# A change to a kernel

A Trainium2 kernel in Tile. Each change is traced through the code before it is run; then its result is given, and at the end why.

## The reference

~~~python
import math
import jax, jax.numpy as jnp
from jax import lax
import numpy as np
D_MODEL = 1024
BATCH = 1
SEQ = 1024
DEPTH = 2
N_A_LAYERS = DEPTH // 2
N_B_LAYERS = DEPTH - N_A_LAYERS
CONV_WIDTH = D_MODEL
CONV_KERNEL = 31
N_HEADS = D_MODEL // 128
HEAD_DIM = 64
V_DIM = 2 * HEAD_DIM
ATTN_WIDTH = N_HEADS * V_DIM
Q_BLOCK = 128
EPS = 1e-6
kernel_name = "yoco_conformer_diffattn_hybrid"
def _rms_norm(x, g):
    xf = x.astype(jnp.float32)
    y = xf * lax.rsqrt(jnp.mean(xf * xf, axis=-1, keepdims=True) + EPS)
    return (y * g.astype(jnp.float32)).astype(x.dtype)
def _layer_norm(x, g, b):
    xf = x.astype(jnp.float32)
    mu = jnp.mean(xf, axis=-1, keepdims=True)
    var = jnp.mean(jnp.square(xf - mu), axis=-1, keepdims=True)
    y = (xf - mu) * lax.rsqrt(var + EPS)
    return (y * g.astype(jnp.float32) + b.astype(jnp.float32)).astype(x.dtype)
def _alibi_slopes():
    i = jnp.arange(1, N_HEADS + 1, dtype=jnp.float32)
    return jnp.exp2(-8.0 * i / N_HEADS)
def _causal_depthwise_conv(u, w, b):
    k = w[:, None, :].astype(u.dtype)
    y = lax.conv_general_dilated(u, k, window_strides=(1,), padding=[(CONV_KERNEL - 1, 0)],
                                 dimension_numbers=("NWC", "WIO", "NWC"),
                                 feature_group_count=u.shape[-1])
    return y + b.astype(u.dtype)
def _conformer_conv_layer(x, g_pre, w_in, w_dw, b_dw, ln_g, ln_b, w_out, g_post):
    h = _rms_norm(x, g_pre)
    u = h @ w_in
    a, b, z = jnp.split(u, 3, axis=-1)
    c = a * jax.nn.sigmoid(b)
    c = _causal_depthwise_conv(c, w_dw, b_dw)
    c = jax.nn.silu(_layer_norm(c, ln_g, ln_b))
    y = (c * jax.nn.silu(z)) @ w_out
    return x + _rms_norm(y, g_post)
def _diff_attention(q, k, v, lam):
    bsz, seq = q.shape[0], q.shape[1]
    nblk = seq // Q_BLOCK
    qb = q.reshape(bsz, nblk, Q_BLOCK, N_HEADS, 2, HEAD_DIM).transpose(1, 0, 2, 3, 4, 5)
    slopes = _alibi_slopes()
    kpos = jnp.arange(seq)
    scale = HEAD_DIM ** -0.5
    def one_block(args):
        qi, blk = args
        qpos = blk * Q_BLOCK + jnp.arange(Q_BLOCK)
        dist = (qpos[:, None] - kpos[None, :]).astype(jnp.float32)
        bias = jnp.where(dist[None] >= 0, -slopes[:, None, None] * dist[None], -jnp.inf)
        s = jnp.einsum("bqhcd,bkhcd->bhcqk", qi, k, preferred_element_type=jnp.float32)
        p = jax.nn.softmax(s * scale + bias[None, :, None], axis=-1)
        attn = p[:, :, 0] - lam * p[:, :, 1]
        return jnp.einsum("bhqk,bkhe->bqhe", attn.astype(v.dtype), v)
    out = lax.map(one_block, (qb, jnp.arange(nblk)))
    return out.transpose(1, 0, 2, 3, 4).reshape(bsz, seq, N_HEADS, V_DIM)
def _diff_attn_layer(x, k, v, layer_idx, g_pre, w_in, lam_p, g_sub, w_out, g_post):
    bsz, seq = x.shape[0], x.shape[1]
    h = _rms_norm(x, g_pre)
    u = h @ w_in
    q = u[..., :2 * N_HEADS * HEAD_DIM].reshape(bsz, seq, N_HEADS, 2, HEAD_DIM)
    z = u[..., 2 * N_HEADS * HEAD_DIM:]
    lam_init = 0.8 - 0.6 * math.exp(-0.3 * layer_idx)
    lp = lam_p.astype(jnp.float32)
    lam = jnp.exp(jnp.sum(lp[0] * lp[1])) - jnp.exp(jnp.sum(lp[2] * lp[3])) + lam_init
    o = _diff_attention(q, k, v, lam)
    o = _rms_norm(o, g_sub) * (1.0 - lam_init)
    o = o.reshape(bsz, seq, ATTN_WIDTH).astype(x.dtype)
    y = (o * jax.nn.silu(z)) @ w_out
    return x + _rms_norm(y, g_post)
def setup_inputs(seed: int = 0) -> dict:
    key = jax.random.key(seed)
    ks = jax.random.split(key, 20)
    D, E, K = D_MODEL, CONV_WIDTH, CONV_KERNEL
    nA, nB = N_A_LAYERS, N_B_LAYERS
    nrm = lambda k, shape, fan: jax.random.normal(k, shape, jnp.float32) * fan ** -0.5
    gain = lambda k, shape: 1.0 + 0.02 * jax.random.normal(k, shape, jnp.float32)
    kv_cols = 2 * N_HEADS * HEAD_DIM + ATTN_WIDTH
    q_cols = 2 * N_HEADS * HEAD_DIM + ATTN_WIDTH
    return {
        "x": jax.random.normal(ks[0], (BATCH, SEQ, D), jnp.float32),
        "a_g_pre": gain(ks[1], (nA, D)),
        "a_w_in": nrm(ks[2], (nA, D, 3 * E), D),
        "a_w_dw": nrm(ks[3], (nA, K, E), K),
        "a_b_dw": 0.02 * jax.random.normal(ks[4], (nA, E), jnp.float32),
        "a_ln_g": gain(ks[5], (nA, E)),
        "a_ln_b": 0.02 * jax.random.normal(ks[6], (nA, E), jnp.float32),
        "a_w_out": nrm(ks[7], (nA, E, D), E),
        "a_g_post": gain(ks[8], (nA, D)),
        "kv_g": gain(ks[9], (D,)),
        "w_kv": nrm(ks[10], (D, kv_cols), D),
        "b_g_pre": gain(ks[11], (nB, D)),
        "b_w_in": nrm(ks[12], (nB, D, q_cols), D),
        "b_lambda": 0.1 * jax.random.normal(ks[13], (nB, 4, HEAD_DIM), jnp.float32),
        "b_g_sub": gain(ks[14], (nB, V_DIM)),
        "b_w_out": nrm(ks[15], (nB, ATTN_WIDTH, D), ATTN_WIDTH),
        "b_g_post": gain(ks[16], (nB, D)),
    }
def reference(x, a_g_pre, a_w_in, a_w_dw, a_b_dw, a_ln_g, a_ln_b, a_w_out, a_g_post,
              kv_g, w_kv, b_g_pre, b_w_in, b_lambda, b_g_sub, b_w_out, b_g_post):
    bsz, seq = x.shape[0], x.shape[1]
    k = v = None
    for l in range(DEPTH):
        if l < N_A_LAYERS:
            x = _conformer_conv_layer(x, a_g_pre[l], a_w_in[l], a_w_dw[l], a_b_dw[l],
                                      a_ln_g[l], a_ln_b[l], a_w_out[l], a_g_post[l])
        else:
            if l == N_A_LAYERS:
                kvh = _rms_norm(x, kv_g) @ w_kv
                k = kvh[..., :2 * N_HEADS * HEAD_DIM].reshape(bsz, seq, N_HEADS, 2, HEAD_DIM)
                v = kvh[..., 2 * N_HEADS * HEAD_DIM:].reshape(bsz, seq, N_HEADS, V_DIM)
            j = l - N_A_LAYERS
            x = _diff_attn_layer(x, k, v, l + 1, b_g_pre[j], b_w_in[j], b_lambda[j],
                                 b_g_sub[j], b_w_out[j], b_g_post[j])
    return x
_drawn_inputs = setup_inputs
def setup_inputs(seed=0):
    import zlib
    import numpy as np
    out = dict(_drawn_inputs(seed))
    spreads = {}
    factors = {'a_g_post': 2.894,
     'kv_g': 3.344,
     'b_g_pre': 3.347,
     'b_lambda': 5.146,
     'b_g_sub': 4.995,
     'b_g_post': 4.947}
    for name, (base, spread) in spreads.items():
        noise = np.random.default_rng([zlib.crc32(name.encode()), seed]).standard_normal(out[name].shape)
        drawn = base * np.exp(spread * noise) if base else spread * noise
        out[name] = __import__('jax').numpy.asarray(drawn.astype(out[name].dtype))
    for name, factor in factors.items():
        out[name] = (out[name] * factor).astype(out[name].dtype)
    return out
~~~

## The kernel

This version passes the check below. Parts that the changes do not touch are left out, as marked.

~~~python
import math
from contextlib import ExitStack
import concourse.bass as bass
import concourse.tile as tile
from concourse import mybir
from concourse.masks import make_identity
from concourse._compat import with_exitstack
F32 = mybir.dt.float32
F32R = mybir.dt.float32r
I32 = mybir.dt.int32
AF = mybir.ActivationFunctionType
ALU = mybir.AluOpType
AX = mybir.AxisListType
PSUM = bass.MemoryType.PSUM
DRAM = bass.MemoryType.DRAM
P = 128
S = 1024
D = 1024
# ... lines 19 to 35 stand in the diff
    def __init__(self, shape, tag=None, phys=None):
        self.shape, self.tag, self.phys = list(shape), tag, phys
        self.lane = None
        self.hist, self.ops, self.left, self.ends = [], set(), 0, {}
    def __getitem__(self, idx):
        idx = idx if isinstance(idx, tuple) else (idx,)
        box = []
        for i, n in enumerate(self.shape):
            s = idx[i] if i < len(idx) else slice(None)
            if isinstance(s, int):
                box.append((s, s + 1))
            else:
                box.append((s.start or 0, n if s.stop is None else s.stop))
        return View(self, box, [lambda ap: ap[idx]],
                    not all(isinstance(s, slice) for s in idx))
    def all(self):
        return self[tuple(slice(None) for _ in self.shape)]
    def ap(self):
        if self.phys is not None:
            return self.phys
        n = math.prod(self.shape[1:])
        ap = self.tag.phys[self.slot][:, :n]
        if len(self.shape) > 2:
            names = "abcde"[: len(self.shape) - 1]
            ap = ap.rearrange(f"p ({' '.join(names)}) -> p {' '.join(names)}",
                              **dict(zip(names, self.shape[1:])))
        return ap
class View:
    def __init__(self, buf, box, steps, _=False):
        self.buf, self.box, self.steps = buf, box, steps
    def _then(self, fn):
        return View(self.buf, self.box, self.steps + [fn])
    def rearrange(self, pat, **kw):
        return self._then(lambda ap: ap.rearrange(pat, **kw))
    def bitcast(self, dt):
        return self._then(lambda ap: ap.bitcast(dt))
# ... lines 72 to 85 left out
    def __init__(self, name, width, bufs, epoch, dtype=F32, space=None):
        self.name, self.width, self.bufs, self.epoch = name, width, bufs, epoch
        self.dtype, self.space = dtype, space
        self.count, self.next = {}, {}
        self.slots = [({}, i) for i in range(bufs)]
        self.phys = None
# ... lines 92 to 102 left out
TUNE = dict(LOOK=0.14, BG=31502, FS=45301, FS0=1201, CS=86770, EV=157158, WT=0.609, CV0=46679,
# ... lines 104 to 176 left out
class Plan:
    def __init__(self, nc):
        self.nc, self.ops, self.tags, self.shift = nc, [], {}, 0
        self.lane, self.gate, self.floor, self.early, self.label = "A", None, 0, False, ""
    def tag(self, name, width, bufs, epoch=None, dtype=F32, space=None):
        self.tags[name] = Tag(name, width, bufs, epoch, dtype, space)
    def tile(self, tag, *shape, lane=None):
        t = self.tags[tag]
        b = Buf([P, *shape], tag=t)
        b.lane = lane or self.lane
        assert math.prod(shape) <= t.width, (tag, shape)
        return b
    def op(self, alts, fn, reads, writes, nbytes=0, gate=None):
        o = Op()
        o.seq = len(self.ops)
        o.shift, o.floor, o.label = self.shift, self.floor, self.label
        o.alts, o.fn, o.args, o.bytes = alts, fn, (reads, writes), nbytes
        o.early = self.early
        o.deps, o.users, o.allocs, o.bufs, o.table, o.soft, o.cols = set(), [], [], set(), None, set(), 128
        if gate is not None:
            o.deps.add(gate)
        for w, views in ((False, reads), (True, writes)):
            for v in views:
# ... lines 200 to 212 left out
                keep = []
# ... lines 214 to 225 left out
    def schedule(self):
# ... lines 227 to 229 left out
        dma = 0.0
# ... lines 231 to 283 left out
        done, order = 0, []
        while done < len(self.ops):
            best = None
            for e in engines:
# ... lines 288 to 309 left out
                if pick is not None:
# ... lines 311 to 314 left out
                    if rush:
                        s, _, pick = min(rush, key=lambda x: x[:2])
# ... lines 317 to 338 left out
            if e == "SP":
                dma = max(s + cost + 650.0, dma) + o.bytes / 360.0
# ... lines 341 to 370 left out
    def emit(self, tc, outer):
# ... lines 372 to 377 left out
        def open_pools(epoch, stack):
            for space in (None, PSUM):
                ts = [t for t in self.tags.values() if t.epoch == epoch and t.space == space]
# ... lines 381 to 385 left out
                for t in ts:
                    t.phys = [pool.tile([P, t.width], t.dtype, name=f"{t.name}_{i}")
# ... lines 388 to 409 left out
    def mm(self, out, pairs, start, stop, cost, gate=None, cols=None):
        k = len(pairs)
        def fn(e, r, w):
            for i in range(k):
                e.matmul(w[0], lhsT=r[2 * i], rhs=r[2 * i + 1], start=start and i == 0,
                         stop=stop and i == k - 1)
        flat = [x for p in pairs for x in p]
        cols = cols or sum(math.prod(b - a for a, b in (y.box if isinstance(y, View) else ((0, P), (0, 1)))[1:])
                   for _, y in pairs)
        out = View(out.buf, out.buf.all().box, out.steps)
        o = self.op([("PE", cost)], fn, flat, [out], 0, gate)
        o.cols = cols * (1 if cost < 400 * k or cols < 200 else 4)
        return o
    def act(self, out, src, func, scale=1.0, bias=0.0, accum=None, psum=False):
        aps = [x for x in (scale, bias) if not isinstance(x, float)]
        cost = 0.833 * out.n + (51 if psum else 93) + 93 * len(aps) + (93 if accum else 0)
        def fn(e, r, w):
            kw = {}
            rest = r[1:]
            kw["scale"] = scale if isinstance(scale, float) else rest.pop(0)
            if not (isinstance(bias, float) and bias == 0.0):
                kw["bias"] = bias if isinstance(bias, float) else rest.pop(0)
            if accum is not None:
                kw["accum_out"] = w[1]
            e.activation(w[0], r[0], func, **kw)
        o = self.op([("ACT", cost)], fn, [src, *aps], [out] + ([accum] if accum else []))
        o.table = {AF.Exp: "exp", AF.Silu: "silu"}.get(func)
        return o
    def copy(self, out, src, psum=False, engines=("ACT",)):
        n = out.n
        cost = {"ACT": 0.833 * n + (51 if psum else 93),
                "DVE": n / (0.96 if psum else 1.92) + 69}
        def fn(e, r, w):
            (e.copy if hasattr(e, "activation") else e.tensor_copy)(w[0], r[0])
        return self.op([(e, cost[e]) for e in engines], fn, [src], [out])
    def tt(self, out, a, b, alu, engines=("DVE",), pool=2.1):
        n = out.n
        cost = {"DVE": n / 0.96 + 69, "POOL": pool * n + 150}
        return self.op([(e, cost[e]) for e in engines],
                lambda e, r, w: e.tensor_tensor(w[0], r[0], r[1], alu), [a, b], [out])
    def ts(self, out, a, s1, s2, o1, o2, fast=False):
        cost = out.n / (1.92 if fast else 0.96) + 69
        sc = [s for s in (s1, s2) if s is not None and not isinstance(s, (int, float))]
        def fn(e, r, w):
            rest = r[1:]
            v = [x if x is None or isinstance(x, (int, float)) else rest.pop(0)
                 for x in (s1, s2)]
            if o2 is None:
                e.tensor_scalar(w[0], r[0], v[0], None, o1)
            else:
                e.tensor_scalar(w[0], r[0], v[0], v[1], o1, o2)
        return self.op([("DVE", cost + 60 * len(sc))], fn, [a, *sc], [out])
    def stt(self, out, a, s, b, o1, o2):
        imm = isinstance(s, float)
        def fn(e, r, w):
            e.scalar_tensor_tensor(w[0], r[0], s if imm else r[2], r[1], o1, o2)
        return self.op([("DVE", out.n / 0.96 + (69 if imm else 129))], fn,
                [a, b] + ([] if imm else [s]), [out])
    def dma(self, out, src, nbytes, gate=None):
# ... lines 469 to 475 stand in the diff
    R = Plan(nc)
    x1_d = Buf([2, P, NT, TH], phys=dr.tile([2, P, NT, TH], F32, name="x1_d"))
# ... lines 478 to 485 stand in the diff
    ones_r = cst.tile([P, P], F32R, name="ones_r")
    nc.vector.tensor_copy(ones_r, ident)
    make_identity(nc, ident)
    warm = cst.tile([P, 1], F32, name="warm")
    nc.vector.memset(warm, 0.0)
    nc.scalar.activation(warm, warm, AF.Exp)
    col_d = cst.tile([P, 1], F32, name="col_d")
    nc.gpsimd.memset(col_d, 1.0 / D)
    col_e = cst.tile([P, 1], F32, name="col_e")
    nc.gpsimd.memset(col_e, 1.0 / P)
    pr = cst.tile([P, C_END], F32, name="pr")
    pr = Buf([P, C_END], phys=pr)
    rn = [Buf([P, TH], phys=cst.tile([P, TH], F32, name=f"rn{t}")) for t in range(2)]
    rt = [Buf([P, 4], phys=cst.tile([P, 4], F32, name=f"rt{t}")) for t in range(2)]
    act = [Buf([P, NT, 2, TH], phys=cst.tile([P, NT, 2, TH], F32R, name=f"act{t}"))
           for t in range(2)]
    R.tag("wraw", 1024, 2)
    R.tag("whl", 2048, 3, dtype=F32R)
    R.tag("tmp", TH, 5)
    R.tag("sm", 4, 24)
    R.tag("sm8", NT, 2)
# ... lines 507 to 526 stand in the diff
        R.tag("vt" + x, 1024, 2 * w - (w == 2), ep, dtype=F32R)
        R.tag("e" + x, w * TH, 5, ep)
        R.tag("at" + x, 1280, w, ep, dtype=F32R)
        R.tag("fx" + x, 1024, 1, ep, dtype=F32R)
        R.tag("dist" + x, w * TH, 1, ep)
        R.tag("og" + x, TH, 2, ep)
# ... lines 533 to 559 stand in the diff
            R.dma(raw[:, ks], src.rearrange("p (k c) -> p k c", c=w)[:, ks], 4 * P * S // parts,
# ... lines 561 to 569 stand in the diff
        cost = 3 * (MM5 if n == TH else MM2)
        for k in range(NT):
            R.mm(out, [(hl[:, w, k, :], a[:, k, x, n0 : n0 + n]) for w, x in THREE],
                 k == 0, k == NT - 1, cost, gate)
    def split(dst, k, src, lo=EITHER):
        R.copy(dst[:, k, 0, :], src)
        R.tt(dst[:, k, 1, :], src, f(dst[:, k, 0, :]), ALU.subtract, lo)
    def rsqrt(v, n, r=None):
        hv, w = (R.tile("sm", n) for _ in range(2))
        r = r or R.tile("sm", n)
        vi, ri = v.all().bitcast(I32), r.all().bitcast(I32)
        R.ts(ri, vi, 1, None, ALU.logical_shift_right, None)
        R.ts(hv.all(), v.all(), -0.5, None, ALU.mult, None)
        R.ts(ri, ri, -1, RSQRT_MAGIC, ALU.mult, ALU.add)
        for _ in range(3):
            R.tt(w.all(), r.all(), r.all(), ALU.mult)
            R.tt(w.all(), w.all(), hv.all(), ALU.mult)
            R.stt(r.all(), w.all(), 1.5, r.all(), ALU.add, ALU.mult)
        return r
    def col_sums(a, colw, tag="o", lane=None):
        m = R.tile(tag, 4, lane=lane)
# ... lines 591 to 593 left out
    def spread(r, dgtag, tag, lane=None):
        cf = R.tile("cf", 2, 4, lane=lane)
        R.copy(cf[:, 0], r, engines=("DVE",))
        R.tt(cf[:, 1], r, f(cf[:, 0]), ALU.subtract)
        dg = R.tile(dgtag, 2, 4, P, lane=lane)
        R.tt(dg.all().rearrange("p x a b -> p (x a) b"),
             ident.unsqueeze(1).to_broadcast([P, 8, P]),
             f(cf.all()).rearrange("p x a -> p (x a)").bc(2, [P, 8, P]), ALU.mult, EITHER)
        rb = R.tile(tag, TH, lane=lane)
        R.mm(rb.all(), [(ones_r, dg[:, x].rearrange("p a b -> p (a b)")) for x in range(2)],
             True, True, 2 * MM5)
        return rb
    def rstd_bc(acc, dgtag, tag, out=None, rcol=None):
        v = R.tile("sm", 4)
        R.ts(v.all(), col_sums(acc, col_d, tag, "S").all(), EPS, None, ALU.add, None)
        rb = spread(rsqrt(v, 4, rcol).all(), dgtag, tag, "S")
        if out is None:
            return rb.all()
        R.copy(out.all(), rb.all(), psum=True)
        return out.all()
    big = ("big0", "big1")
    stat = (("dg0", "pjB"), ("fxa", "pjA"))
# ... lines 616 to 622 stand in the diff
        R.dma(lam.all(), prm[:, C_LAM : C_LAM + 256].rearrange("p (a b c) -> p a b c", a=2, b=2),
              4 * P * 256)
        lv = lam.all()
        R.op([("DVE", 200.0)], lambda e, r, w: e.tensor_tensor(
            w[0], r[0][:, :, 0, :], r[0][:, :, 1, :], ALU.mult), [lv], [prod.all()])
        R.op([("DVE", 200.0)], lambda e, r, w: e.tensor_reduce(w[0], r[0], AX.X, ALU.add),
             [prod.all()], [lsum.all()])
        R.act(lsum.all(), lsum.all(), AF.Exp)
        R.tt(nlam.all(), lsum[:, 1:2], lsum[:, 0:1], ALU.subtract)
        R.ts(nlam.all(), nlam.all(), -LAMBDA_INIT, None, ALU.add, None)
        R.ts(gsub.all(), pr[:, C_GSUB : C_GSUB + 1], 0.5 * (1.0 - LAMBDA_INIT), None, ALU.mult,
             None)
# ... lines 635 to 666 stand in the diff
            else:
                R.tt(terms[k % 2].all(), terms[k % 2].all(), sq.all(), ALU.add, EITHER)
        R.early = False
        R.tt(terms[0].all(), terms[0].all(), terms[1].all(), ALU.add, EITHER)
        rstd_bc(terms[0], "dg0", "o", rn[0])
        params()
# ... lines 673 to 682 stand in the diff
        for k in range(NT):
# ... lines 684 to 764 stand in the diff
        acc = R.tile("acc", TH)
# ... lines 766 to 801 stand in the diff
            last = R.act(y[:, c, :], py.all(), AF.Copy, scale=col(C_GPOST, c), psum=True)
        R.gate = last
        return y, acc
# ... lines 805 to 821 stand in the diff
            R.dma(x1_d[t, :, c, :], y[:, c, :], 4 * P * TH)
        R.label = f"pr{t}"
# ... lines 824 to 830 stand in the diff
            for k in range(NT):
                R.mm(pv[tt // 2][:, tt % 2, :],
                     [(act[t][:, k, x, ts], hv[k // 4][:, w, k % 4, :]) for x, w in THREE],
                     k == 0, k == NT - 1, 3 * MM2, hv[1].done)
        for tt in range(4):
            vo = R.tile("tmp", 2, 2, P)
            R.shift -= TUNE["EV"]
            src = pv[tt // 2][:, tt % 2, :].rearrange("p (j c) -> p j c", j=2)
            hi = vo[:, :, 0, :].bitcast(F32R)
            lo = vo[:, :, 1, :].bitcast(F32R)
            r = rt[t][:, tt : tt + 1]
            R.act(hi, src, AF.Copy, scale=r, psum=True)
            R.stt(lo, src, r, f(hi), ALU.mult, ALU.subtract)
            R.shift += TUNE["EV"]
            R.dma(v_d[2 * hp : 2 * hp + 2, t, :, tt].rearrange("j p u c -> p j u c"), vo.all(),
# ... lines 846 to 852 stand in the diff
        R.shift -= TUNE["EV"]
        R.tt(pz.all(), pz.all(), rn[t].all(), ALU.mult)
        R.act(zs.all(), pz.all(), AF.Tanh, scale=0.5, psum=True)
# ... lines 856 to 890 stand in the diff
    R.gate = gate0
    def make_dist(t):
        BW = (t + 1) * TH
        dist = R.tile("dist" + "ab"[t], BW)
        R.op([("POOL", 1900.0)], lambda e, r, w: e.iota(
            w[0], pattern=[[1, BW]], base=P - BW, channel_multiplier=-1,
            allow_small_or_imprecise_dtypes=True), [], [dist.all()])
        R.op([("POOL", 1300.0)], lambda e, r, w: e.affine_select(
# ... lines 899 to 901 left out
    def halves(c):
        return slice(64 * c, 64 * c + 64), slice(64 - 64 * c, 128 - 64 * c)
    def qkproj(h, t, gates=None):
        R.label = f"qk{t}{h}"
        old, gate = R.gate, None
        if gates is not None:
            R.gate, gate = gates
# ... lines 909 to 915 stand in the diff
        qn = R.tile("tmp", TH)
        R.shift -= TUNE["EV"]
        R.tt(qn.all(), pq.all(), rn[t].all(), ALU.mult)
        for c in range(2):
            own, oth = halves(c)
            R.copy(q_[own, c, :], qn[own])
            R.tt(q_[oth, c, :], qn[own], f(q_[own, c, :]), ALU.subtract, EITHER)
        R.shift += TUNE["EV"]
        ks = []
        if t:
            k_ = R.tile("ks" + x, 2, 2, TH)
# ... lines 927 to 933 stand in the diff
        kn = R.tile("tmp", TH)
        R.shift -= TUNE["EV"]
        R.tt(kn.all(), pk.all(), rn[t].all(), ALU.mult)
        for c in range(2):
            own, oth = halves(c)
            R.copy(k_[own, c, 0, :], kn[own])
            R.tt(k_[own, c, 1, :], kn[own], f(k_[own, c, 0, :]), ALU.subtract, EITHER)
            R.dma(f(k_[oth, c]), f(k_[own, c]), 4 * 64 * 2 * TH)
            if t == 0:
                R.dma(k_d[h, :, c], f(k_[own, c]), 4 * 64 * 2 * TH)
        R.shift += TUNE["EV"]
        ks.append(k_)
        R.gate = old
# ... lines 947 to 949 left out
    def load_head(h, t):
        R.label = f"l{t}{h}"
        x = "ab"[t]
# ... lines 953 to 962 left out
        R.label = f"s{j}{h}"
# ... lines 964 to 1000 left out
    def values(h, j, aw, hf):
        R.label = f"o{j}{h}"
        x = "ab"[j // 2]
        if j % 2 == 0:
            hf.og = R.tile("og" + x, TH)
            hf.sq = R.tile("osq" + x, TH)
        o_ps = R.tile("o", 2 * P)
        for kp in range(j + 1):
# ... lines 1009 to 1021 left out
            for i, (kk, qq) in enumerate(blocks):
                k0 = (2 * kp + kk) * P
# ... lines 1024 to 1034 left out
    def finish(h, t, hf):
        R.label = f"f{t}{h}"
# ... lines 1037 to 1045 left out
        rb = spread(r.all(), "fx" + "ab"[t], "t")
# ... lines 1047 to 1054 left out
    def out_first():
        R.label = "c"
        acc = R.tile("accB", TH)
        for c in range(NT):
            R.label = f"c{c}"
            hw = wprep(wBo[c])
            py = R.tile("pj", TH)
# ... lines 1062 to 1064 left out
            else:
                sq = R.tile("tmp", TH)
                R.act(sq.all(), py.all(), AF.Square, psum=True)
                R.tt(acc.all(), acc.all(), sq.all(), ALU.add)
            ys = R.tile("tmp", TH)
            R.act(ys.all(), py.all(), AF.Copy, scale=col(C_BGPOST, c), psum=True)
            R.dma(y_d[:, c, :], ys.all(), 4 * P * TH)
        rb = rn[0]
# ... lines 1073 to 1076 left out
            ys, x1 = R.tile("tmp", TH), R.tile("tmp", TH)
# ... lines 1078 to 1083 left out
    def out_second(gate):
        R.label = "d"
        G = NT // 2
        hw = []
        for i in range(NT):
            hw.append(wprep(wBo2[i], n_k=2, tag="whl" if i < 3 else "hwC", lo=EITHER))
        R.label = "dx"
        gb = R.tile("gb", D)
        R.dma(gb.all(), gpost, 4 * P * D)
        x1 = act[0]
        x1t = R.tile("x1t", NT, TH)
# ... lines 1095 to 1103 left out
        yg = R.tile("yg", 4, 2, TH)
        ss = R.tile("ssC", 4, 2)
# ... lines 1106 to 1110 left out
        def evac(py, tau, half):
            sq = R.tile("sqC", TH)
            R.act(sq.all(), py.all(), AF.Square, accum=ss[:, tau, half : half + 1], psum=True)
            R.tt(yg[:, tau, half, :], py.all(), gb[:, half * TH : (half + 1) * TH], ALU.mult)
        R.label = "dm"
        py = [R.tile(tag, TH) for tag in ("pj", "pj", "pjC", "pjC")]
# ... lines 1117 to 1124 left out
            p1 = R.tile(("pjC", "pjC", "pj", "pj")[tau], TH)
# ... lines 1126 to 1130 left out
                o = R.tile("yr", TH)
# ... lines 1132 to 1135 left out
    def attention(t, gate=None):
        base = R.shift
        def fill(h):
            lane = R.lane
# ... lines 1140 to 1147 left out
        ats = [R.tile("at" + "ab"[t], 2, 5, P) for _ in range(1 + t)]
        for a in ats:
            R.op([("DVE", 350.0)], lambda e, r, w: e.tensor_scalar(
                w[0], ident.unsqueeze(1).to_broadcast([P, 2, P]), 0.0, None, ALU.mult), [],
                [a[:, :, 0, :]])
# ... lines 1153 to 1178 left out
    R.lane, R.gate = "C", None
    load_act(0)
    R.gate = R.ops[-1]
    R.shift += TUNE["CS"]
    gate2, gate3 = out_first()
    R.shift -= TUNE["CS"]
    R.lane, R.gate = "B", gate1
    attention(1, ends)
    R.gate = gate2
    load_act(1)
    out_second(gate3)
    R.emit(tc, ctx)
    return R
def kernel(x, a_g_pre, a_w_in, a_w_dw, a_b_dw, a_ln_g, a_ln_b, a_w_out, a_g_post, kv_g, w_kv,
           b_g_pre, b_w_in, b_lambda, b_g_sub, b_w_out, b_g_post):
    import numpy as np
    import concourse.bacc as bacc
    from concourse.bass_utils import run_bass_kernel_spmd
    def chan(v):
        return np.asarray(v).reshape(NT, P).T
# ... lines 1199 to 1213 stand in the diff
        "wK": tiles(wkv[:, :D]),
        "wV": np.ascontiguousarray(wv.reshape(NH // 2, 2, P, 8 * P)),
        "wB": tiles(np.asarray(b_w_in)[0]),
        "wBo": tiles(np.asarray(b_w_out)[0]),
        "wBo2": np.ascontiguousarray(
            np.asarray(b_w_out)[0].reshape(4, 2, P, 2, TH).transpose(3, 0, 2, 1, 4).reshape(
                NT, P, 2 * TH)),
        "gpost": np.ascontiguousarray(np.broadcast_to(np.asarray(b_g_post), (P, D))),
    }
    nc = bacc.Bacc("TRN2", target_bir_lowering=False, num_devices=1)
    args = [nc.dram_tensor(n, a.shape, mybir.dt.from_np(a.dtype), kind="ExternalInput").ap()
            for n, a in arrays.items()]
    args.append(nc.dram_tensor("outT", (D, TH), F32, kind="ExternalOutput").ap())
    args.append(nc.dram_tensor("out2", (TH, D), F32, kind="ExternalOutput").ap())
    with tile.TileContext(nc) as tc:
        trunk(tc, *args)
    r = run_bass_kernel_spmd(nc, [arrays], core_ids=[0])
    res = r.results[0]
    return np.concatenate([res["outT"].T, res["out2"]], axis=0)[None]
~~~

## The check

Each version is built for the chip and then run in the instruction-level simulator with its race detector on. The run must end, and the outputs must be finite and agree with the reference within bounds. A version can fail by a data race, a semaphore race, a deadlock, NaN or inf, wrong values, a read of memory that it has not written, or a refusal by the build. The simulator fills memory that was never written with NaN and refuses most reads of bytes that still belong to an earlier tile. Tile gives a tile its slot at its first write; tiles of one tag take their slots in the order in which the code first writes them, while other ready work may be reordered; a deadlock over slots is found when the kernel is built.

## Change 1, to the kernel above

~~~diff
--- before.py
+++ after.py
@@ -19,17 +19,20 @@
 NT = 8
 TH = 512
 KW = 31
-HALO = KW - 1
+PH = 8
+GC = P // PH
+SH = 5
+GB = 4
 NH = 8
 EPS = 1e-6
 LAMBDA_INIT = 0.8 - 0.6 * math.exp(-0.3 * 2)
 MASK = -1e37
 RSQRT_MAGIC = 0x5F3759DF
 THREE = ((0, 0), (0, 1), (1, 0))
-C_GPRE, C_BDW, C_LNG, C_LNB, C_GPOST, C_KVG, C_BGPRE, C_BGPOST = range(0, 64, 8)
-C_GSUB = 64
-C_WDW = 65
-C_END = C_WDW + NT * KW
+C_GPRE, C_LNG, C_LNB, C_GPOST, C_KVG, C_BGPRE, C_BGPOST = range(0, 56, 8)
+C_GSUB = 56
+C_BCV = 57
+C_END = C_BCV + 64
 C_LAM = C_END
 DIRECT = 2
 class Buf:
@@ -469,7 +472,7 @@
         return self.op([("SP", 475.0)], lambda e, r, w: e.dma_start(w[0], r[0]), [src], [out], nbytes,
                        gate)
 @with_exitstack
-def trunk(ctx: ExitStack, tc, xT, prm, wA, wAo, wK, wV, wB, wBo, wBo2, gpost, outT, out2):
+def trunk(ctx: ExitStack, tc, xT, xP, wC, prm, wA, wAo, wK, wV, wB, wBo, wBo2, gpost, outT, out2):
     nc = tc.nc
     cst = ctx.enter_context(tc.tile_pool(name="cst", bufs=1))
     dr = ctx.enter_context(tc.tile_pool(name="dr", bufs=1, space=DRAM))
@@ -478,8 +481,10 @@
     v_d = Buf([NH, 2, P, 4, 2, P], phys=dr.tile([NH, 2, P, 4, 2, P], F32, name="v_d"))
     sz_d = Buf([NH, 2, P, TH], phys=dr.tile([NH, 2, P, TH], F32, name="sz_d"))
     go_d = Buf([2, P, NH, 2, TH], phys=dr.tile([2, P, NH, 2, TH], F32, name="go_d"))
-    sza_d = Buf([NT, P, TH], phys=dr.tile([NT, P, TH], F32, name="sza_d"))
+    ca_d = Buf([NT, P, S], phys=dr.tile([NT, P, S], F32, name="ca_d"))
+    cv_d = Buf([NT, P, S], phys=dr.tile([NT, P, S], F32, name="cv_d"))
     k_d = Buf([NH, 64, 2, 2, TH], phys=dr.tile([NH, 64, 2, 2, TH], F32, name="k_d"))
+    w_d = Buf([4 * NH, P, 2 * S], phys=dr.tile([4 * NH, P, 2 * S], F32, name="w_d"))
     y_d = Buf([P, NT, TH], phys=dr.tile([P, NT, TH], F32, name="y_d"))
     ident = cst.tile([P, P], F32, name="ident")
     nc.gpsimd.memset(ident, 1.0)
@@ -507,20 +512,21 @@
     R.tag("pj", TH, 2, space=PSUM)
     R.tag("t", TH, 1, space=PSUM)
     R.tag("o", TH, 1, space=PSUM)
-    R.tag("big0", NT * (HALO + TH), 1, (0, 0))
-    R.tag("sz0", NT * TH, 1, (0, 0))
-    R.tag("whl0", 2048, 2, (0, 0), dtype=F32R)
-    R.tag("sq0", TH, 3, (0, 0))
-    R.tag("dg0", 1024, 1, (0, 0), dtype=F32R)
-    R.tag("big1", NT * (HALO + TH), 1, (0, 1))
-    R.tag("cv", TH, 2, (0, 1))
-    R.tag("acc", TH, 1, (0, 1))
-    R.tag("pacc", TH, 2, (0, 1))
-    R.tag("prod", TH, 2, (0, 1))
-    R.tag("msum", TH, 1, (0, 1))
-    R.tag("pjA", TH, 2, (0, 1), space=PSUM)
-    R.tag("pjB", TH, 2, (0, 0), space=PSUM)
-    for w, ep in ((1, (1, 1)), (2, (2, 2))):
+    R.tag("wc", GB * SH * P, 2, (0, 0))
+    R.tag("cc", S, 2, (0, 0))
+    R.tag("xq", NT * (P + 4), 2, (0, 0))
+    R.tag("yq", S, 2, (0, 0))
+    R.tag("sz", NT * TH, 2, (1, 1))
+    R.tag("big0", NT * TH, 1, (0, 1))
+    R.tag("dg0", 1024, 1, (0, 1), dtype=F32R)
+    R.tag("big1", NT * TH, 1, (0, 2))
+    R.tag("acc", TH, 1, (0, 2))
+    R.tag("prod", TH, 2, (0, 2))
+    R.tag("xr", TH, 2, (0, 2))
+    R.tag("msum", TH, 2, (0, 1))
+    R.tag("pjA", TH, 2, (0, 2), space=PSUM)
+    R.tag("pjB", TH, 2, (0, 1), space=PSUM)
+    for w, ep in ((1, (2, 2)), (2, (3, 3))):
         x = "ab"[w - 1]
         R.tag("ks" + x, 4 * TH, 2 * w - (w == 2), ep, dtype=F32R)
         R.tag("qs" + x, 2 * TH, 2, ep, dtype=F32R)
@@ -533,27 +539,33 @@
         R.tag("osq" + x, TH, 1, ep)
         R.tag("szt" + x, TH, w, ep)
         R.tag("s" + x, w * TH, 2, ep, space=PSUM)
-    R.tag("accB", TH, 1, (2, 2))
+    R.tag("accB", TH, 1, (3, 3))
     R.tag("cf", 8, 2, dtype=F32R)
-    R.tag("hwC", 2048, 5, (3, 3), dtype=F32R)
-    R.tag("gb", D, 1, (3, 3))
-    R.tag("x1t", 8 * TH, 1, (3, 3))
-    R.tag("yg", 8 * TH, 1, (3, 3))
-    R.tag("ssC", 8, 1, (3, 3))
-    R.tag("sqC", TH, 2, (3, 3))
-    R.tag("yr", TH, 4, (3, 3))
-    R.tag("pjC", TH, 4, (3, 3), space=PSUM)
+    R.tag("hwC", 2048, 5, (4, 4), dtype=F32R)
+    R.tag("gb", D, 1, (4, 4))
+    R.tag("x1t", 8 * TH, 1, (4, 4))
+    R.tag("yg", 8 * TH, 1, (4, 4))
+    R.tag("ssC", 8, 1, (4, 4))
+    R.tag("sqC", TH, 2, (4, 4))
+    R.tag("yr", TH, 4, (4, 4))
+    R.tag("pjC", TH, 4, (4, 4), space=PSUM)
     f = lambda v: v.bitcast(F32)
-    MM5, MM2 = 215.0, 108.5
-    EITHER = ("DVE", "POOL")
+    MM5, MM2 = 231.0, 117.0
+    EITHER = ("DVE",)
     def col(base, k):
         return pr[:, base + k : base + k + 1]
-    def wprep(src, gain=None, n_k=NT, k0=0, tag="whl", lo=("POOL",), parts=1):
+    kept = set()
+    def wprep(src, gain=None, n_k=NT, k0=0, tag="whl", lo=("DVE",), parts=1, keep=None):
         w = S // n_k
         sh, R.shift = R.shift, R.shift - TUNE["WP"]
         lb, R.label = R.label, R.label + "w"
-        raw = R.tile("wraw", n_k, w)
-        hl = R.tile(tag, 2, n_k, w)
+        wl = "W" if R.lane in "BF" and tag == "whl" else R.lane
+        hl = R.tile(tag, 2, n_k, w, lane=wl)
+        if keep is not None and keep in kept:
+            hl.done = R.dma(f(hl.all()).rearrange("p u k c -> p (u k c)"), w_d[keep], 2 * 4 * P * S, R.gate)
+            R.shift, R.label = sh, lb
+            return hl
+        raw = R.tile("wraw", n_k, w, lane=wl)
         n = n_k // parts
         for a in range(0, n_k, n):
             ks = slice(a, a + n)
@@ -561,9 +573,12 @@
                   R.gate)
             if gain is not None:
                 g = gain[0][:, gain[1] + k0 : gain[1] + k0 + n_k].bc(2, [P, n_k, w])
-                R.tt(raw.all(), raw.all(), g, ALU.mult, ("POOL",), 1.665)
+                R.tt(raw.all(), raw.all(), g, ALU.mult)
             R.copy(hl[:, 0, ks], raw[:, ks])
             hl.done = R.tt(hl[:, 1, ks], raw[:, ks], f(hl[:, 0, ks]), ALU.subtract, lo)
+        if keep is not None:
+            kept.add(keep)
+            R.dma(w_d[keep], f(hl.all()).rearrange("p u k c -> p (u k c)"), 2 * 4 * P * S)
         R.shift, R.label = sh, lb
         return hl
     def proj(out, hl, a, n0=0, n=TH, gate=None):
@@ -616,7 +631,6 @@
     nlam = Buf([P, 1], phys=cst.tile([P, 1], F32, name="nlam"))
     gsub = Buf([P, 1], phys=cst.tile([P, 1], F32, name="gsub"))
     def params():
-        R.ts(pr[:, C_WDW:C_END], pr[:, C_WDW:C_END], 0.5, None, ALU.mult, None)
         lam = R.tile("tmp", 2, 2, 64)
         prod = R.tile("tmp", 2, 64)
         lsum = R.tile("sm", 2)
@@ -635,32 +649,32 @@
     cb = [None, None]
     msum = [None, None]
     sz = [None, None]
+    rA = [None, None]
     def start_first():
-        cb[0] = R.tile(big[0], NT, HALO + TH)
-        xh = lambda k: cb[0][:, k, HALO:]
+        cb[0] = R.tile(big[0], NT, TH)
+        xh = lambda k: cb[0][:, k, :]
         def load(k):
-            R.dma(xh(k), xT[k * P : (k + 1) * P, :TH], 4 * P * TH)
+            R.dma(xh(k), xP[k * P : (k + 1) * P, :TH], 4 * P * TH)
         def prep(k):
             R.act(act[0][:, k, 0, :], xh(k), AF.Copy, scale=col(C_GPRE, k))
             R.stt(act[0][:, k, 1, :], xh(k), col(C_GPRE, k), f(act[0][:, k, 0, :]), ALU.mult,
                   ALU.subtract)
         R.early = True
-        R.dma(pr[:, :C_BDW], prm[:, :C_BDW], 4 * P * C_BDW)
+        R.dma(pr[:, :C_LNG], prm[:, :C_LNG], 4 * P * C_LNG)
         load(0)
         prep(0)
         hb = wprep(wA[NT], lo=EITHER, parts=2)
         for k in range(1, 4):
             load(k)
             prep(k)
-        ha = wprep(wA[0], tag="whl0", lo=EITHER, parts=2)
+        ha = wprep(wA[0], lo=EITHER, parts=2)
         for k in range(4, NT):
             load(k)
             prep(k)
-        R.dma(pr[:, C_BDW:], prm[:, C_BDW:C_END], 4 * P * (C_END - C_BDW))
-        R.op([("POOL", 400.0)], lambda e, r, w: e.memset(w[0], 0.0), [], [cb[0][:, :, 0:HALO]])
+        R.dma(pr[:, C_LNG:], prm[:, C_LNG:C_END], 4 * P * (C_END - C_LNG))
         terms = []
         for k in range(NT):
-            sq = R.tile("sq0", TH)
+            sq = R.tile("tmp", TH)
             R.tt(sq.all(), xh(k), xh(k), ALU.mult, EITHER)
             if k < 2:
                 terms.append(sq)
@@ -673,10 +687,11 @@
         return rn[0], hb, ha
     def start_second():
         R.label = "start1"
-        xh = lambda k: cb[1][:, k, HALO:]
+        cb[1] = R.tile(big[1], NT, TH)
+        xh = lambda k: cb[1][:, k, :]
         for k in range(NT):
-            R.dma(xh(k), xT[k * P : (k + 1) * P, TH:], 4 * P * TH)
-        acc = R.tile("sq0", TH)
+            R.dma(xh(k), xP[k * P : (k + 1) * P, TH:], 4 * P * TH)
+        acc = R.tile("acc", TH)
         for k in range(NT):
             sq_add(0, acc, k, xh(k))
         rb = rstd_bc(acc, "dg0", "pjA")
@@ -684,81 +699,74 @@
             R.label = f"x{k}"
             R.stt(xh(k), xh(k), col(C_GPRE, k), rb, ALU.mult, ALU.mult)
             split(act[1], k, xh(k))
-    def ab(t, c, rb=None, hb=None, ha=None):
+    def ab(t, c, cc, hb, ha):
         R.label = f"ab{t}{c}"
-        hb = hb or wprep(wA[NT + c])
-        pb_ = R.tile("pjA" if t else "pj", TH)
+        rb = None if t else rn[0]
+        pb_ = R.tile("pj", TH)
         proj(pb_.all(), hb, act[t])
-        ha = ha or wprep(wA[c], tag="whl" if t else "whl0")
         sg = R.tile("tmp", TH)
         if rb is None:
             R.act(sg.all(), pb_.all(), AF.Tanh, scale=0.5, psum=True)
         else:
             R.tt(sg.all(), pb_.all(), rb.all(), ALU.mult)
             R.act(sg.all(), sg.all(), AF.Tanh, scale=0.5)
-        pa_ = R.tile("pjA" if t else "pjB", TH)
+        pa_ = R.tile("pjA", TH)
         proj(pa_.all(), ha, act[t])
-        R.stt(cb[t][:, c, HALO:], sg.all(), 1.0, pa_.all(), ALU.add, ALU.mult)
+        o = cc[:, t * TH : (t + 1) * TH]
+        R.stt(o, sg.all(), 1.0, pa_.all(), ALU.add, ALU.mult)
         if rb is not None:
-            R.tt(cb[t][:, c, HALO:], cb[t][:, c, HALO:], rb.all(), ALU.mult, EITHER)
-        if t == 0:
-            R.act(cb[1][:, c, 0:HALO], cb[0][:, c, TH : TH + HALO], AF.Copy)
-    def conv(cs, t):
-        R.label = f"cv{t}{cs[0]}"
-        pt, sh = TUNE[f"PT{t}"], TUNE[f"CV{t}"]
-        R.shift += sh
-        accs = {}
-        for c in cs:
-            pacc = R.tile("pacc", TH)
-            accs[c] = pacc.all()
-            for j in range(pt):
-                w = col(C_WDW + c * KW, j)
-                src = cb[t][:, c, j : j + TH]
-                if j == 0:
-                    R.act(pacc.all(), src, AF.Copy, scale=w)
-                else:
-                    pd = R.tile("prod", TH)
-                    R.act(pd.all(), src, AF.Copy, scale=w)
-                    R.tt(pacc.all(), pacc.all(), pd.all(), ALU.add, ("POOL",))
-        R.label = f"cd{t}{cs[0]}"
-        d = [R.tile("cv", TH).all() for _ in cs]
-        for j in range(pt, KW):
-            for i, c in enumerate(cs):
-                w = col(C_WDW + c * KW, j)
-                src = cb[t][:, c, j : j + TH]
-                if j == pt:
-                    R.ts(d[i], src, w, col(C_BDW, c), ALU.mult, ALU.add, fast=True)
-                    continue
-                if j == KW - 1:
-                    R.tt(d[i], d[i], accs[c], ALU.add)
-                R.stt(src if j == KW - 1 else d[i], src, w, d[i], ALU.mult, ALU.add)
-        for c in cs:
+            R.tt(o, o, rb.all(), ALU.mult)
+    def conv(c, cc):
+        R.label = f"cv{c}"
+        R.dma(ca_d[c], cc.all(), 4 * P * S)
+        xq = R.tile("xq", NT, P + 4)
+        R.op([("POOL", 250.0)], lambda e, r, w: e.memset(w[0], 0.0), [], [xq[:, :, 0:4]])
+        for s in range(PH):
+            R.dma(xq[s * GC : (s + 1) * GC, :, 4:],
+                  ca_d[c, :, s * P : (s + 1) * P].rearrange("(g a) n -> a g n", a=GC), 4 * GC * S)
+        yq = R.tile("yq", NT, P)
+        for g0 in range(0, NT, GB):
+            wc = R.tile("wc", GB, SH, P)
+            R.dma(wc.all().rearrange("p a b c -> p (a b c)"),
+                  wC[c * (NT // GB) + g0 // GB], 4 * P * GB * SH * P)
+            ps = R.tile("pjB", GB, P)
+            for i in range(GB):
+                R.mm(ps[:, i, :], [(wc[:, i, m, :], xq[:, g0 + i, 4 - m : 4 - m + P])
+                                   for m in range(SH)], True, True, SH * 4 * P / 2.4,
+                     cols=4 * SH * P)
+            for i in range(GB):
+                R.act(yq[:, g0 + i, :], ps[:, i, :], AF.Identity, scale=0.5,
+                      bias=col(C_BCV, c * NT + g0 + i), psum=True)
+        for s in range(PH):
+            R.dma(cv_d[c, :, s * P : (s + 1) * P].rearrange("(g a) n -> a g n", a=GC),
+                  yq[s * GC : (s + 1) * GC], 4 * GC * S)
+        for t in range(2):
+            R.dma(cb[t][:, c, :], cv_d[c, :, t * TH : (t + 1) * TH], 4 * P * TH)
             if c == 1:
                 msum[t] = R.tile("msum", TH)
-                R.tt(msum[t].all(), cb[t][:, 0, HALO:], cb[t][:, 1, HALO:], ALU.add, EITHER)
+                R.tt(msum[t].all(), cb[t][:, 0, :], cb[t][:, 1, :], ALU.add)
             elif c > 1:
-                R.tt(msum[t].all(), msum[t].all(), cb[t][:, c, HALO:], ALU.add, EITHER)
-        R.shift -= sh
+                R.tt(msum[t].all(), msum[t].all(), cb[t][:, c, :], ALU.add)
     def zproj():
-        sz[0] = R.tile("sz0", NT, TH)
+        for t in range(2):
+            sz[t] = R.tile("sz", NT, TH)
         for c in range(NT):
             R.label = f"z{c}"
             hz = wprep(wA[2 * NT + c])
-            pz = R.tile("pjA", TH)
-            proj(pz.all(), hz, act[0])
-            R.tt(sz[0][:, c, :], pz.all(), rn[0].all(), ALU.mult)
-            R.act(sz[0][:, c, :], sz[0][:, c, :], AF.Silu)
-            pz = R.tile("pjA", TH)
-            proj(pz.all(), hz, act[1])
-            zs = R.tile("tmp", TH)
-            R.act(zs.all(), pz.all(), AF.Silu, psum=True)
-            R.dma(sza_d[c], zs.all(), 4 * P * TH)
-    SPARE = ("cv", "pacc") * 4
+            for t in range(2):
+                pz = R.tile("pjA", TH)
+                proj(pz.all(), hz, act[t])
+                z = sz[t][:, c, :]
+                if t == 0:
+                    R.tt(z, pz.all(), rn[0].all(), ALU.mult)
+                    R.act(z, z, AF.Silu)
+                else:
+                    R.act(z, pz.all(), AF.Silu, psum=True)
     def sq_add(t, acc, k, src, psum=False):
         if k == 0:
             R.act(acc.all(), src, AF.Square, psum=psum)
         else:
-            sq = R.tile("prod" if t else "sq0", TH, lane="S")
+            sq = R.tile("prod", TH, lane="S")
             R.act(sq.all(), src, AF.Square, psum=psum)
             R.tt(acc.all(), acc.all(), sq.all(), ALU.add, EITHER)
     def sq_sum(t, get):
@@ -766,36 +774,47 @@
         for k in range(NT):
             sq_add(t, acc, k, get(k))
         return acc
-    def lnorm(t):
-        R.label = f"ln{t}"
-        mu = R.tile("pjA" if t else "pjB", TH, lane="S")
-        R.mm(mu.all(), [(ones_r.bitcast(F32), msum[t].all())], True, True, 860.0)
+    def lnorm():
+        rb = [None, None]
+        for t in range(2):
+            R.label = f"ln{t}"
+            mu = R.tile("pjB", TH, lane="S")
+            R.mm(mu.all(), [(ones_r.bitcast(F32), msum[t].all())], True, True, 860.0)
+            for c in range(NT):
+                v = cb[t][:, c, :]
+                R.stt(v, mu.all(), -1.0 / D, v, ALU.mult, ALU.add)
+            rb[t] = rstd_bc(sq_sum(t, lambda k: cb[t][:, k, :]), "dg0", "pjB", rn[t])
         for c in range(NT):
-            v = cb[t][:, c, HALO:]
-            R.stt(v, mu.all(), -1.0 / D, v, ALU.mult, ALU.add)
-        rb = rstd_bc(sq_sum(t, lambda k: cb[t][:, k, HALO:]), *stat[t], rn[t])
-        for c in range(NT):
-            R.label = f"ln{t}{c}"
-            v = cb[t][:, c, HALO:]
-            if t == 0:
-                z = sz[0][:, c, :]
-            else:
-                zt = R.tile(SPARE[c], TH)
-                R.dma(zt.all(), sza_d[c], 4 * P * TH)
-                z = zt.all()
-            o = R.tt(v, v, rb, ALU.mult, EITHER)
-            if c == 0:
-                R.gate = o
-            R.act(v, v, AF.Silu, scale=col(C_LNG, c), bias=col(C_LNB, c))
-            R.tt(v, v, z, ALU.mult, EITHER)
-            split(act[t], c, v)
+            for t in range(2):
+                R.label = f"ln{t}{c}"
+                v = cb[t][:, c, :]
+                o = R.tt(v, v, rb[t], ALU.mult)
+                if c == 0 and t == 0:
+                    R.gate = o
+                R.act(v, v, AF.Silu, scale=col(C_LNG, c), bias=col(C_LNB, c))
+                R.tt(v, v, sz[t][:, c, :], ALU.mult)
+        for t in range(2):
+            for c in range(NT):
+                R.label = f"sp{t}{c}"
+                for x in range(2):
+                    dst = act[t][:, c, x, :].rearrange("p (n s) -> p s n", s=PH)
+                    for u in range(2):
+                        src = cb[u][:, c, :].rearrange("p (s n) -> p s n", s=PH // 2)._then(
+                            lambda ap: ap[:, :, 64 * t : 64 * t + 64])
+                        d = dst._then(lambda ap, u=u: ap[:, 4 * u : 4 * u + 4])
+                        if x == 0:
+                            R.copy(d, src)
+                        else:
+                            hi = f(act[t][:, c, 0, :]).rearrange("p (n s) -> p s n", s=PH)._then(
+                                lambda ap, u=u: ap[:, 4 * u : 4 * u + 4])
+                            R.tt(d, src, hi, ALU.subtract)
     def ymm(t):
         R.label = f"y{t}"
         y = R.tile(big[t], NT, TH)
         acc = R.tile("acc", TH)
         for c in range(NT):
             R.label = f"y{t}{c}"
-            hw = wprep(wAo[c], tag="whl" if t else "whl0")
+            hw = wprep(wAo[c])
             py = R.tile("pjA" if t else ("pj", "pjB")[c % 2], TH)
             proj(py.all(), hw, act[t])
             sq_add(t, acc, c, py.all(), True)
@@ -805,17 +824,13 @@
     def ypost(t, y, acc):
         R.label = f"post{t}"
         rb = rstd_bc(acc, *stat[t], rn[t])
-        x0 = R.tile("sz0", NT, TH, lane="Z") if t == 0 else None
-        xs = []
-        for c in range(NT):
-            xr = R.tile(SPARE[c], TH).all() if t else x0[:, c, :]
-            R.dma(xr, xT[c * P : (c + 1) * P, t * TH : (t + 1) * TH], 4 * P * TH)
-            xs.append(xr)
         acc = R.tile("acc", TH)
         for c in range(NT):
             R.label = f"p{t}{c}"
             R.tt(y[:, c, :], y[:, c, :], rb, ALU.mult, EITHER)
-            R.tt(y[:, c, :], y[:, c, :], xs[c], ALU.add, EITHER)
+            xr = R.tile("xr", TH)
+            R.dma(xr.all(), xT[c * P : (c + 1) * P, t * TH : (t + 1) * TH], 4 * P * TH)
+            R.tt(y[:, c, :], y[:, c, :], xr.all(), ALU.add, EITHER)
             split(act[t], c, y[:, c, :])
             R.label = f"ps{t}{c}"
             sq_add(t, acc, c, y[:, c, :])
@@ -824,7 +839,7 @@
         rstd_bc(acc, *stat[t], rn[t], rt[t])
     def vproj(hp, t):
         R.label = f"v{t}{hp}"
-        hv = [wprep(wV[hp, kh], (pr, C_KVG), 4, 4 * kh) for kh in range(2)]
+        hv = [wprep(wV[hp, kh], (pr, C_KVG), 4, 4 * kh, keep=3 * NH + 2 * hp + kh) for kh in range(2)]
         pv = [R.tile("pj", 2, 2 * P) for _ in range(2)]
         for tt in range(4):
             ts = slice(tt * P, (tt + 1) * P)
@@ -846,7 +861,7 @@
                   4 * P * TH)
     def zbproj(h, t):
         R.label = f"zb{t}{h}"
-        hz = wprep(wB[NH + h], (pr, C_BGPRE))
+        hz = wprep(wB[NH + h], (pr, C_BGPRE), keep=NH + h)
         pz = R.tile("pj", TH)
         proj(pz.all(), hz, act[t])
         zs = R.tile("tmp", TH)
@@ -856,35 +871,21 @@
         R.stt(zs.all(), zs.all(), 1.0, pz.all(), ALU.add, ALU.mult)
         R.shift += TUNE["EV"]
         R.dma(sz_d[h, t], zs.all(), 4 * P * TH)
-    pairs = [(0, 1), (2, 3), (4, 5), (6, 7)]
     R.floor = 1 << 30
     rb0, *first = start_first()
     R.floor = len(R.ops)
-    cb[1] = R.tile(big[1], NT, HALO + TH)
-    for i in range(4):
-        for c in pairs[i]:
-            ab(0, c, rb0, *(first if c == 0 else ()))
-        if i == 0:
-            start_second()
-        if i:
-            conv(pairs[i - 1], 0)
-    conv(pairs[3], 0)
-    R.lane = "Z"
-    R.shift += TUNE["ZS"]
+    start_second()
+    for c in range(NT):
+        R.label = f"w{c}"
+        hb, ha = first if c == 0 else (wprep(wA[NT + c]), wprep(wA[c]))
+        cc = R.tile("cc", S)
+        for t in range(2):
+            ab(t, c, cc, hb, ha)
+        conv(c, cc)
     zproj()
-    R.shift -= TUNE["ZS"]
-    R.lane = "A"
-    lnorm(0)
+    lnorm()
     ypost(0, *ymm(0))
     gate0 = R.gate
-    R.gate = None
-    R.lane = "Z"
-    for c in range(NT):
-        ab(1, c)
-    R.lane = "A"
-    for i in range(4):
-        conv(pairs[i], 1)
-    lnorm(1)
     ypost(1, *ymm(1))
     gate1 = R.gate
     R.lane = "B"
@@ -909,7 +910,7 @@
         x = "ab"[t]
         gq = R.tile("sm8", NT)
         R.ts(gq.all(), pr[:, C_BGPRE : C_BGPRE + NT], 0.125 * 2.0 ** (h + 1), None, ALU.mult, None)
-        hq = wprep(wB[h], (gq, 0))
+        hq = wprep(wB[h], (gq, 0), keep=h)
         q_ = R.tile("qs" + x, 2, TH)
         pq = R.tile("pj", TH)
         proj(pq.all(), hq, act[t], gate=gate)
@@ -927,7 +928,7 @@
             for side in halves(0):
                 R.dma(f(k_[side]), k_d[h], 4 * P * 2 * TH)
             ks.append(k_)
-        hk = wprep(wK[h], (pr, C_KVG))
+        hk = wprep(wK[h], (pr, C_KVG), keep=2 * NH + h)
         k_ = R.tile("ks" + x, 2, 2, TH)
         pk = R.tile("pj", TH)
         proj(pk.all(), hk, act[t])
@@ -1199,15 +1200,30 @@
     def tiles(w):
         w = np.asarray(w).reshape(NT, P, -1, P)
         return np.ascontiguousarray(w.transpose(2, 1, 0, 3).reshape(w.shape[2], P, NT * P))
-    taps = np.asarray(a_w_dw)[0].reshape(KW, NT, P).transpose(2, 1, 0).reshape(P, NT * KW)
+    taps = np.asarray(a_w_dw)[0]
+    wc = np.zeros((NT, NT, PH, GC, SH, PH, GC), np.float32)
+    tc_ = taps.reshape(KW, NT, NT, GC)
+    a_ = np.arange(GC)
+    for m in range(SH):
+        for r in range(PH):
+            for s in range(PH):
+                d = PH * m + r - s
+                if 0 <= d < KW:
+                    wc[:, :, s, a_, m, r, a_] = tc_[KW - 1 - d]
+    wc = wc.reshape(NT, NT // GB, GB, P, SH * P).transpose(0, 1, 3, 2, 4)
+    bcv = np.asarray(a_b_dw)[0].reshape(64, GC).T
+    bcv = np.broadcast_to(bcv, (PH, GC, 64)).reshape(P, 64)
     lam = np.broadcast_to(np.asarray(b_lambda)[0].reshape(1, 256), (P, 256))
     prm = np.ascontiguousarray(np.concatenate(
-        [chan(a_g_pre), chan(a_b_dw), chan(a_ln_g), chan(a_ln_b), chan(a_g_post), chan(kv_g),
-         chan(b_g_pre), chan(b_g_post), np.asarray(b_g_sub).reshape(P, 1), taps, lam], axis=1))
+        [chan(a_g_pre), chan(a_ln_g), chan(a_ln_b), chan(a_g_post), chan(kv_g),
+         chan(b_g_pre), chan(b_g_post), np.asarray(b_g_sub).reshape(P, 1), bcv, lam], axis=1))
     wkv = np.asarray(w_kv)
     wv = wkv[:, D:].reshape(2, 4, P, NH // 2, 2 * P).transpose(3, 0, 2, 1, 4)
     arrays = {
         "xT": np.ascontiguousarray(np.asarray(x)[0].T),
+        "xP": np.ascontiguousarray(
+            np.asarray(x)[0].T.reshape(D, S // PH, PH).transpose(0, 2, 1).reshape(D, S)),
+        "wC": np.ascontiguousarray(wc.reshape(NT * (NT // GB), P, GB * SH * P)),
         "prm": prm,
         "wA": tiles(np.asarray(a_w_in)[0]),
         "wAo": tiles(np.asarray(a_w_out)[0]),
~~~

### Trace

1. Hunks in order.
   - Constants: `PH=8, GC=16, SH=5, GB=4`; `pr` shrinks to 121 columns.
   - `trunk` gains `xP`, `wC`. DRAM gains `ca_d`, `cv_d`, `w_d`; `sza_d` goes.
   - Tags: `wc`, `cc`, `xq`, `yq` in (0,0); `sz` in (1,1); later epochs move up one; `whl0`, `sq0`, `cv`, `pacc` go.
   - `EITHER` becomes DVE only. `wprep` takes `keep`, lane "W" and a DRAM cache.
   - `params` loses the tap scaling. `start_first` and `start_second` read `xP`.
   - `ab` writes `cc`; `conv` becomes matmuls in `pjB`; `zproj` keeps both `sz`.
   - `lnorm` handles both halves and un-permutes into `act`; `ymm` and `ypost` change tags.
   - `vproj`, `zbproj`, `qkproj` pass `keep`. The main order becomes `ab`, `conv`, `zproj`, `lnorm`. The host builds `wc`, `bcv`, `xP`.

2. SBUF space, in bytes per partition. Constants: ident and ones 1024, `pr` 484 padded to 512, `rn` 4096, `act` 65536, seven small tiles at 32 each 224; sum 71392. Global tags: `wraw` 8192, `whl` 24576, `tmp` 10240, `sm` 768, `sm8` 64, `cf` 64; sum 43904. Base 115296. Epoch 0: `wc` 20480, `cc` 8192, `xq` 8448, `yq` 8192, `big0` 16384, `dg0` 4096, `msum` 4096, `big1` 16384, `acc` 2048, `prod` 4096, `xr` 4096; sum 96512. Total 211808. The Trainium skill's SBUF page gives about 208 KiB usable, so about 1,000 bytes remain. The last attention epoch sums to 96256, a little less. Space holds.

3. PSUM banks: `pj` 2, `t` 1, `o` 1, `pjA` 2, `pjB` 2 make 8 in epoch 0. In epoch 2 `pjB` is closed and `sa` takes 2; in epoch 3 `sb` takes 4. No refusal here.

4. Is the host permutation the one the device assumes? `xP` is reshaped to (D, 128, 8) and transposed, so column `s*128+n` holds time `8n+s`. Half 0 is phases 0 to 3, half 1 phases 4 to 7. Every projection in `ab` and `zproj` is per time column, so the order does not matter to it.

5. Conv taps. Partition `s*16+a` of `xq` holds channel `g*16+a` at phase s; rhs `xq[:, g0+i, 4-m : 4-m+P]` reads time `8(n-m)+s`. The output at `r*16+a` is time `8n+r`, so the lag is `8m+r-s`, which is `d`, with tap `KW-1-d`. The first trip m=0 reads 4:132, the last m=4 reads 0:128. m=5 would start at lag 33 > 30, so `SH=5` suffices. Columns 0:4 are written by the `memset` and 4: by eight DMAs covering all 128 partitions. The fancy index into `wc` gives (8,8,16), matching `tc_[...]`.

6. Scale and bias: the Tanh form leaves a factor 2, and `scale=0.5` precedes `bias=col(C_BCV, c*NT+g0+i)`. `bcv` is (128,64) with column `c*8+g`. That agrees with the reference conv. GpSimd touches only SBUF here.

7. Four accumulation groups share one `ps` bank. Would `start` of group i+1 damage group i? Each group is one op of five matmuls, finished before the next starts, and the Trainium skill's PSUM page says `first_mm` clears bits, not data. `mm` also widens the write box to the whole buffer, so later matmuls are ordered against readers. Closed.

8. `ca_d`, `cv_d`, `w_d` are `Buf`s, so writes and reads of them are recorded by box through `op`. Cache keys: q 0–7, z 8–15, K 16–23, V 24–31; 32 rows exist. Each first use with a key writes `w_d[keep]` in the plan before a later use reads it. The two V halves are (2,4,256), 2048 wide, the same as the rest. Lane handling inside `schedule` is not printed, so nothing is concluded about it.

9. `conv` DMA writes `cb[t][:, c, :]` over the old x. The earlier readers (`prep`, squares, `split`) read the same buffer and are recorded. `msum` has two slots for t=0,1. `big0` is reused by `ymm(0)` only after `cb[0]`'s last reader in the `sp` loops. `sz` is written in `zproj` for all c and both t before `lnorm` reads it.

10. `lnorm` statistics: `mu` comes from `ones_r` times `msum`, `-1/D` is applied, and the squared sum gives `rn[t]`. Each time column is independent, so the permuted order is harmless. `rn[0]` is overwritten after `zproj` read it, in program order.

11. Un-permuting. Destination: `act[t][:, c, x, :].rearrange("p (n s) -> p s n", s=PH)` is [P,8,64], and `ap[:, 4*u:4*u+4]` takes phases 4u to 4u+3. Source: `cb[u]` as [P,4,128], needing n from `64t` to `64t+64`. The algebra is right, and shapes agree at [P,4,64].

12. When is the source slice evaluated? The line is `lambda ap: ap[:, :, 64 * t : 64 * t + 64]`, with no default argument, whereas the neighbours bind `u=u`. `_then` only appends: `return View(self.buf, self.box, self.steps + [fn])`. The steps cannot run in `lnorm`, because `Buf.ap` uses `self.tag.phys[self.slot]`, `Tag.__init__` sets `self.phys = None`, and `t.phys = [pool.tile(...` is in `emit`, called at the end of `trunk`.

13. So the lambda reads `lnorm`'s cell for `t` after `lnorm` has returned. Its last loop is `for t in range(2)`, leaving t = 1. First trip t=0, c=0, x=0, u=0: the destination is `act[0]` phases 0–3, bound eagerly through `act[t]`; the source at emit is n 64:128, not 0:64. Middle trip t=0, c=4, u=1: again 64:128. Last trip t=1: 64:128, right.

14. Effect: `act[0]` receives the values of times 512–1023 for all channels, in both the high and low parts, since `R.tt(d, src, hi, ...)` uses the same source. All bytes read were written, so there is no NaN and no stale read. `ymm(0)` then yields y for tokens 512–1023, and `ypost` adds it to x of tokens 0–511. The first half is wrong, and its K and V feed the second half too. Boxes are not narrowed by `_then`, so the plan's dependencies still cover everything.

15. `t` elsewhere: `wprep`, `conv` and `ab` index with `t` through `__getitem__`, whose `idx` is bound per call. Only this lambda is late.

16. Weighing: space fits by about 1,000 bytes, conv and cache check out, and the printed lines give no race. The late-bound `t` is certain on every schedule and gives finite, wrong data. The forecast is that the run ends and the comparison with the reference fails; unseen slot scheduling is the remaining uncertainty.

Verdict before the run: it gives wrong values (chance of passing: 4 in 100).

### Result

The version gave wrong values.

~~~text
output 0 (1, 1024, 1024): relative error 1.069e+00 (under 2e-2 is asked for); farthest at (0, 231, 570): -20.921472549438477 for 16.444259643554688
~~~

## Trying a fix

Steps 12 to 14 found this fault. The error of 1.069 at token 231, channel 570 lies in the first half, which `act[0]` feeds; `ap[:, :, 64 * t : 64 * t + 64]` reads `t` as 1 at emit. The repair must bind `t` when the lambda is made, as its neighbours bind `u`.

~~~diff
--- before.py
+++ after.py
@@ -801,5 +801,5 @@
                     for u in range(2):
                         src = cb[u][:, c, :].rearrange("p (s n) -> p s n", s=PH // 2)._then(
-                            lambda ap: ap[:, :, 64 * t : 64 * t + 64])
+                            lambda ap, t=t: ap[:, :, 64 * t : 64 * t + 64])
                         d = dst._then(lambda ap, u=u: ap[:, 4 * u : 4 * u + 4])
                         if x == 0:
~~~

With `t=t` the source for `act[0]` is n 0:64 and for `act[1]` n 64:128, which is what the destination's [P,8,64] view expects. The patch changes no tile, box, count or order, so the space total and the dependencies that let the failing version run to its end stay as they were. The remaining risk is a second wrong value hidden behind this one, in the convolution or the weight cache; both were traced and agreed with the reference. Chance of passing: 93 in 100.

The patched version passed the check.

The run confirms that binding `t` cures the fault, with no tile, box or dependency added and nothing given up; it was the simulator's, not a chip's. "The error of 1.069 at token 231, channel 570" misreads the message: 1.069e+00 is the whole output's relative error, and at that point the value is -20.92 for 16.44. Step 8 left the cache's lanes open, so the weight cache was not wholly traced.

## Why change 1 failed

The deciding rule is Python's: a closure looks a free variable up when it is called, while a default argument is evaluated when the lambda is made. It decides here because the code records views first and resolves them in `emit`.

Before the change `lnorm` filled `act[t]` through `split(act[t], c, v)`, whose views came from `__getitem__`, where `idx` is local to each call. The un-permuting copies brought in a lambda whose body reads the loop's `t` itself, so that its slice is computed only when the view is resolved.

A chip would be harmed as well: the emitted instructions themselves name the wrong columns.

The trace in hindsight. The real cause was reached. Steps 12 and 13 decided it, and the passing run bears them out.

Step 15 is false in one detail: it lists `wprep` among the functions that index with `t`, but `wprep` has no `t`; the forecast does not depend on it. Recounted: 71392 + 43904 + 96512 = 211808 bytes, about 1,000 under the roughly 208 KiB usable; the attention epoch gives 96256; m=5 starts at lag 33; the cache keys fill 32 rows.

Step 12 infers the deferral, since the code that applies `steps` is left out; the result and the one-line repair support it. Step 8 left the lanes in `schedule` open and step 16 the slot scheduling. The patched version, which differs only by `t=t`, settles these for the simulator.

To carry over. Where a kernel records operations now and resolves their views at emit time, check each lambda whose call is put off for a variable of the enclosing function that changes after the lambda is made, and put the value it has when the lambda is made into the slice. A default argument, or a variable local to a function called once per trip, keeps the value of its own trip. A lambda that is called before the variable changes needs neither.
